# A change to a kernel

A Trainium2 kernel in raw Bass. Each change is traced through the code before it is run; then its result is given, and at the end why.

## The inputs

From the reference program:

~~~python
D_MODEL = 1024
BATCH = 1
SEQ = 256
DEPTH = 2
GRID_W = 64
CTX_LEN = 256
CONV_W = 256
CONV_K = 31
RET_HEADS = 6
RET_DK = 32
RET_DV = 64
RET_W = RET_HEADS * RET_DV
RET_CHUNK = 128
RET_GN_EPS = 1e-5
MLA_HEADS = 6
MLA_Q_RANK = 192
MLA_KV_RANK = 128
MLA_D_NOPE = 64
MLA_D_ROPE = 32
MLA_D_V = 64
MLA_W = MLA_HEADS * MLA_D_V
MLA_SCALE = (MLA_D_NOPE + MLA_D_ROPE) ** -0.5
Q_BLOCK = 128
MIX_W = CONV_W + RET_W + MLA_W
ROPE_DIM = 32
ROPE_PAIRS = ROPE_DIM // 4
ROPE_BASE = 10000.0
N_EXPERTS = 16
N_GROUPS = 4
EXPERTS_PER_GROUP = N_EXPERTS // N_GROUPS
TOP_K = 2
D_EXPERT = 256
EPS = 1e-6
IN_SIZES = (2 * CONV_W, RET_HEADS * RET_DK, RET_HEADS * RET_DK, RET_W, RET_W, RET_W,
            MLA_Q_RANK, MLA_KV_RANK, MLA_D_ROPE)
IN_COLS = 2 * CONV_W + 2 * RET_HEADS * RET_DK + 3 * RET_W + MLA_Q_RANK + MLA_KV_RANK + MLA_D_ROPE
kernel_name = "hymba_conv_retnet_mla_groupmoe_dit"
_drawn_inputs = setup_inputs
def setup_inputs(seed: int = 0) -> dict:
    key = jax.random.key(seed)
    ks = jax.random.split(key, 24)
    f32 = jnp.float32
    def nrm(k, shape, scale):
        return jax.random.normal(k, shape, f32) * scale
    D = D_MODEL
    return {
        "x": nrm(ks[0], (BATCH, SEQ, D), 1.0),
        "c": nrm(ks[1], (BATCH, D), 1.0),
        "ctx": nrm(ks[2], (BATCH, CTX_LEN, D), 1.0),
        "c_ctx": nrm(ks[3], (D,), 1.0),
        "ada_w": nrm(ks[4], (DEPTH, D, 6 * D), 0.5 * D ** -0.5),
        "ada_b": nrm(ks[5], (DEPTH, 6 * D), 0.02),
        "norm1_w": 1.0 + nrm(ks[6], (DEPTH, D), 0.05),
        "norm2_w": 1.0 + nrm(ks[7], (DEPTH, D), 0.05),
        "w_in": nrm(ks[8], (DEPTH, D, IN_COLS), D ** -0.5),
        "conv_dw": nrm(ks[9], (DEPTH, CONV_K, CONV_W), CONV_K ** -0.5),
        "conv_b": nrm(ks[10], (DEPTH, CONV_W), 0.02),
        "conv_ln_w": 1.0 + nrm(ks[11], (DEPTH, CONV_W), 0.05),
        "conv_ln_b": nrm(ks[12], (DEPTH, CONV_W), 0.02),
        "mla_q_norm_w": 1.0 + nrm(ks[13], (DEPTH, MLA_Q_RANK), 0.05),
        "mla_w_uq": nrm(ks[14], (DEPTH, MLA_Q_RANK, MLA_HEADS * (MLA_D_NOPE + MLA_D_ROPE)), MLA_Q_RANK ** -0.5),
        "mla_kv_norm_w": 1.0 + nrm(ks[15], (DEPTH, MLA_KV_RANK), 0.05),
        "mla_w_ukv": nrm(ks[16], (DEPTH, MLA_KV_RANK, MLA_HEADS * (MLA_D_NOPE + MLA_D_V)), MLA_KV_RANK ** -0.5),
        "w_out": nrm(ks[17], (DEPTH, MIX_W, D), MIX_W ** -0.5),
        "router_w": nrm(ks[18], (D, N_EXPERTS), D ** -0.5),
        "router_bias": nrm(ks[19], (N_EXPERTS,), 0.01),
        "moe_w_gate": nrm(ks[20], (DEPTH, N_EXPERTS, D, D_EXPERT), D ** -0.5),
        "moe_w_up": nrm(ks[21], (DEPTH, N_EXPERTS, D, D_EXPERT), D ** -0.5),
        "moe_w_down": nrm(ks[22], (DEPTH, N_EXPERTS, D_EXPERT, D), D_EXPERT ** -0.5),
        "final_norm_w": 1.0 + nrm(ks[23], (D,), 0.05),
    }
def setup_inputs(seed=0):
    import zlib
    import numpy as np
    out = dict(_drawn_inputs(seed))
    spreads = {}
    factors = {'conv_b': 8.0,
     'conv_ln_w': 2.747,
     'conv_ln_b': 5.76,
     'mla_q_norm_w': 8.0,
     'mla_kv_norm_w': 8.0}
    for name, (base, spread) in spreads.items():
        noise = np.random.default_rng([zlib.crc32(name.encode()), seed]).standard_normal(out[name].shape)
        drawn = base * np.exp(spread * noise) if base else spread * noise
        out[name] = __import__('jax').numpy.asarray(drawn.astype(out[name].dtype))
    for name, factor in factors.items():
        out[name] = (out[name] * factor).astype(out[name].dtype)
    return out
~~~

## The kernel

This version passes the check below. Parts that the changes do not touch are left out, as marked.

~~~python
from contextlib import ExitStack
import concourse.bass as bass
from concourse import mybir
P = 128
D = 1024
DEPTH = 2
SEQ = 256
NT = 4
KD = D // P
CONV_W, CONV_K = 256, 31
HEADS, RET_DK, RET_DV = 6, 32, 64
CHUNK_PAD = SEQ + CONV_K - 1
Q_RANK, KV_RANK, D_NOPE, D_ROPE, D_V = 192, 128, 64, 32, 64
# ... lines 14 to 16 left out
N_GROUPS = N_EXPERTS // EPG
EPS, GN_EPS = 1e-6, 1e-5
QKW, VW = 2 * HEADS * RET_DK, HEADS * RET_DV
# ... lines 20 to 22 left out
SLOTS = (N_GROUPS + 1) * GROUP_SLOTS
SLOT_W = D + N_EXPERTS
# ... lines 25 to 30 left out
CONV_U, QK_U, V_U, LAT_U, GF_U, GB_U = range(6)
UNIT_COLS = [(0, 512), (512, QKW), (896, VW), (2048, LATW), (1280, VW), (1664, VW)]
N_WSLOT = 3
SCALE_Q, SHIFT_Q, GATE_Q = 0, 1, 2
MOD_UNITS = [(SHIFT_Q, 0), (SHIFT_Q, 1), (SCALE_Q, 0), (SCALE_Q, 1), (GATE_Q, 0), (GATE_Q, 1)]
def gamma(h):
    return 1.0 - 2.0 ** (-5.0 - h)
# ... lines 38 to 53 left out
        for slot, unit in [(c, ("out", l, c)) for c in range(2)] + \
# ... lines 55 to 63 left out
def build(nc, dram, out):
    units, in_slot, layer_ends, mods = plan()
    unit_at = {u: n for n, u in enumerate(units)}
    mod_at = {m: n for n, m in enumerate(mods)}
    slot_at = {n: (j, ns.index(n)) for j, ns in enumerate(in_slot) for n in ns}
    ada_per_layer = 12
# ... lines 70 to 73 left out
    def before(l, per):
        return sum(per[:l])
    with ExitStack() as ctx:
        def sb(name, shape, dt=F32):
            return ctx.enter_context(nc.sbuf_tensor(name, shape, dt))
        def sem(name):
            return ctx.enter_context(nc.semaphore(name))
        ps = ctx.enter_context(nc.psum_tensor("ps", [P, 8, 512], F32))
        wring = sb("wring", [P, N_WSLOT, 4096])
        x = sb("x", [P, NT, D])
# ... lines 84 to 90 stand in the diff
        v_mla = sb("v_mla", [P, NT, HEADS * D_V])
        o_mla = sb("o_mla", [P, NT, HEADS * D_V])
        stage = sb("stage", [P, 1536])
        tmp = sb("tmp", [P, 768])
        w_uq = sb("w_uq", [P, 2, HEADS * D_QK])
        w_ukv = sb("w_ukv", [P, HEADS * P])
        cqT = sb("cqT", [P, 2, 512])
        ckvT = sb("ckvT", [P, 512])
        sel = sb("sel", [P, 2, P])
        ident = sb("ident", [P, P])
        ones_mean = sb("ones_mean", [P, P])
        rope = sb("rope", [P, 2, 2, D_ROPE])
# ... lines 103 to 121 left out
        tri = sb("tri", [P, P])
# ... lines 123 to 130 left out
        norm_w = work1[:, D:2 * D]
        v_ret = tokens[:, 0:NT * VW].rearrange("p (t n) -> p t n", t=NT)
        gate_act = tokens[:, NT * VW:3 * NT * VW].rearrange("p (f t n) -> p f t n", f=2, t=NT)
# ... lines 134 to 136 left out
        zero_rows = tokens[:, 0:SLOT_W]
        slot_hT = hT_buf[:, :].rearrange("p (b c k n) -> p b c k n", b=2, c=2, k=KD)
# ... lines 139 to 145 stand in the diff
        conv_in = work2[:, 0:2 * 2 * CHUNK_PAD].rearrange("p (c s n) -> p c s n", c=2, s=2)
        conv_sq = work2[:, 0:1024].rearrange("p (c n) -> p c n", c=2)
# ... lines 148 to 153 left out
        qk_tok = stage[:, 0:NT * QKW].rearrange("p (t n) -> p t n", t=NT)
# ... lines 155 to 166 left out
        def unit_view(n):
            kind = units[n][0]
            cols = UNIT_COLS[units[n][2]][1] if kind == "in" else 512
            return wring[:, slot_at[n][0], 0:KD * cols].rearrange("p (k n) -> p k n", k=KD)
        def mod_rows(l, a, u):
            if a == 0:
                held = (v_mla, o_mla)[u // 3][:, :, :].rearrange("p t n -> p (t n)")
                return held[:, u % 3 * 512:u % 3 * 512 + 512]
            if u >= 4:
# ... lines 176 to 181 stand in the diff
        s_small = sem("s_small")
        s_wslot = [sem(f"s_wslot{j}") for j in range(N_WSLOT)]
# ... lines 184 to 191 left out
        s_ada_rows = sem("s_ada_rows")
        s_ada_bc = sem("s_ada_bc")
        s_mod = sem("s_mod")
# ... lines 195 to 201 left out
        s_sig = sem("s_sig")
        s_glu = sem("s_glu")
        s_pad = sem("s_pad")
        s_proj_ps = sem("s_proj_ps")
        s_proj = sem("s_proj")
        s_qk_rope = sem("s_qk_rope")
        s_qkT_ps = sem("s_qkT_ps")
        s_qkT = sem("s_qkT")
# ... lines 210 to 213 left out
        s_latT = sem("s_latT")
# ... lines 215 to 218 left out
        s_csq = sem("s_csq")
        s_cvar_ps = sem("s_cvar_ps")
# ... lines 221 to 226 stand in the diff
        s_retT = sem("s_retT")
        s_retT_ps = sem("s_retT_ps")
# ... lines 229 to 284 left out
        slots = nc.dram_tensor("slots", (SLOTS, SLOT_W), F32, kind="Internal").ap()
        y_slots = nc.dram_tensor("y_slots", (SLOTS, D), F32, kind="Internal").ap()
# ... lines 287 to 293 stand in the diff
            return sum(NORM_TILES[:l]) + (0, 4, 4 + NQ[l])[a] if l < DEPTH else sum(NORM_TILES)
        PROJ_JOBS = [[(u, t) for u in (QK_U, V_U, LAT_U, GF_U, GB_U) for t in range(NT if u < GF_U else NQ[l])]
                     for l in range(DEPTH)]
        per_proj = [len(j) for j in PROJ_JOBS]
        MLA_JOBS = [[("k", h) for h in range(HEADS)] + [("v", t) for t in range(NT)] +
                    [("q", t, half) for t in range(NQ[l]) for half in range(2)] for l in range(DEPTH)]
        per_mla = [len(j) for j in MLA_JOBS]
        ATTN = [[(t, h) for t in range(NQ[l]) for h in range(HEADS)] for l in range(DEPTH)]
# ... lines 302 to 312 left out
        def w_wait(eng, n):
            slot, turn = slot_at[n]
            eng.wait_ge(s_wslot[slot], 16 * (turn + 1))
# ... lines 316 to 327 left out
        def _(sp):
            def load_unit(n):
                u = units[n]
                l = u[1]
                slot, turn = slot_at[n]
                if turn:
                    last = in_slot[slot][turn - 1]
                    if last < layer_ends[0] <= n:
                        sp.wait_ge((s_gu_used, s_gu_used, s_dn_used)[slot], EPG * groups_before(1))
                    else:
                        sp.wait_ge(*freed(last))
                if u[0] == "ada":
                    a, j = u[2], u[3]
                    q, half = MOD_UNITS[j]
# ... lines 342 to 350 left out
                elif u[0] == "in":
                    c0, w = UNIT_COLS[u[2]]
# ... lines 353 to 413 left out
            for l in range(DEPTH):
# ... lines 415 to 427 left out
                for n in range(layer_ends[l - 1] if l else 0, layer_ends[l]):
# ... lines 429 to 433 left out
                    if units[n] == ("ada", l + 1, 0, 1):
                        load_norm_w(l + 1, 0)
# ... lines 436 to 443 stand in the diff
                            (r_bias[:, :], dram["router_bias"].rearrange("(a n) -> a n", a=1).to_broadcast([P, N_EXPERTS])),
                        ):
                            sp.dma_start(dst, src).then_inc(s_const, 16)
                        sp.wait_ge(s_fill, 1)
                        for j in range(SLOTS // P):
                            sp.dma_start(slots[j * P:(j + 1) * P, :], zero_rows).then_inc(s_filled, 16)
# ... lines 450 to 452 left out
            sp.wait_ge(s_mod, len(mods))
            sp.dma_start(norm_w, dram["final_norm_w"].rearrange("(a n) -> a n", a=1).to_broadcast([P, D])).then_inc(s_normw, 16)
            for t in range(2):
                sp.wait_ge(s_final, t + 1)
                sp.dma_start(out[0, t * P:(t + 1) * P, :], h_tok[:, (norm_base(DEPTH, 0) + t) % 2, :]).then_inc(s_out, 16)
# ... lines 458 to 465 stand in the diff
            per = lambda a, b: sum(4 if i < NQ[a] else 2 for i in range(b))
            return sum(per(a, NT) for a in range(l)) + per(l, t)
        @block.tensor
        def _(pe):
            T = nc.tensor
            def modulate(l, a, u):
# ... lines 472 to 474 left out
                if n >= 2:
                    pe.wait_ge(s_ada_rows, n - 1)
                for step in range(2):
                    for strip in range(4):
                        k = 2 * strip + step
                        last = T.matmul(ps[32 * strip:32 * strip + 32, (6 if a and u < 4 else 0) + n % 2, :], c_pad[:, k, :], w[:, k, :],
                                        start=(step == 0), stop=(step == 1),
                                        tile_position=(0, 32 * strip))
                last.then_inc(s_ada_part, 1)
            def broadcast(l, a, u):
                pe.wait_ge(s_ada_rows, ada_at(l, a, u) + 1)
                for s in range(2):
                    if (l, a, u, s) in mod_at:
                        b = mod_at[(l, a, u, s)]
                        if b >= 2:
                            pe.wait_ge(s_mod, b - 1)
# ... lines 491 to 503 left out
            def project_conv(l):
# ... lines 505 to 508 left out
                pe.wait_ge(s_ada_rows, l * ada_per_layer + (6 if l else 4))
                pe.wait_ge(s_mod, mod_at[(l, 0, 4, 0)])
# ... lines 511 to 516 left out
            def project(l, us):
                for i, (u, t) in enumerate(PROJ_JOBS[l]):
# ... lines 519 to 525 left out
                    if i >= 2:
                        pe.wait_ge(s_proj, j - 1)
# ... lines 528 to 531 left out
            def transpose_qk(l):
                for t in range(NT):
                    if t < 2:
                        pe.wait_ge(s_qk_rope, 2 * l + t + 1)
                    else:
                        pe.wait_ge(s_proj, before(l, per_proj) + t + 1)
                        pe.wait_ge(s_qkT, 2 * (NT * l + t - 1))
# ... lines 539 to 543 left out
            def transpose_latents(l):
                pe.wait_ge(s_qkT, 2 * NT * (l + 1))
                for t in range(NT):
                    pe.wait_ge(s_lat_norm, NT * l + t + 1)
                    if t >= 2:
                        pe.wait_ge(s_latT, lat_evacs(l, t - 1))
                    for f, (c0, w) in enumerate(((0, 96), (96, 96), (192, 128), (320, 32))):
                        if f < 2 and t >= NQ[l]:
                            continue
                        last = T.transpose(ps[0:w, 6 + t % 2, f * P:(f + 1) * P], lat_tok[:, t, c0:c0 + w], ident[:, :])
# ... lines 554 to 609 stand in the diff
                for i in range(2):
                    for h in range(HEADS):
                        bank, c0 = RET_BANKS[i][h // 4]
                        c0 += h % 4 * P
                        last = T.transpose(ps[:, bank, c0:c0 + P], retT[:, h, tok(i)], ident[:, :])
                    last.then_inc(s_retT_ps, 1)
            def conv_mean(l):
                for f in range(2):
                    pe.wait_ge(s_mask[f], before(l, per_ret) + HEADS)
# ... lines 619 to 629 left out
            def mla_job(l, i):
                job = MLA_JOBS[l][i]
                j = before(l, per_mla) + i
                bank = 2 + j % 2
# ... lines 634 to 642 left out
                else:
                    _, t, half = job
# ... lines 645 to 664 left out
            def attention(l):
# ... lines 666 to 673 left out
                def scores(i):
                    t, h = items[i]
                    if i >= 2:
                        pe.wait_ge(s_exp, n0 + i - 1)
                    keys = slice(0, 512) if t < 2 else slice(SEQ, 512)
                    T.matmul(ps[:, (n0 + i) % 2, 0:keys.stop - keys.start], qT[:, h, tok(t)], KT[:, h, keys],
                             start=True, stop=True).then_inc(s_score_ps, 1)
# ... lines 681 to 904 left out
            pe.wait_ge(s_cond, 16 * N_COND)
# ... lines 906 to 912 left out
            pe.wait_ge(s_x, 16 * N_X)
            for l in range(DEPTH):
# ... lines 915 to 920 left out
                pe.wait_ge(s_glu, 2 * (l + 1))
                pe.wait_ge(s_sig, 2 * (l + 1))
# ... lines 923 to 928 left out
                for u in (4, 5):
                    modulate(l, 1, u)
# ... lines 931 to 936 stand in the diff
                pe.wait_ge(s_small, 16 * N_SMALL * (l + 1))
                for i in range(10):
# ... lines 939 to 964 left out
        def _(act):
            S = nc.scalar
            steps = [0]
            def chain(ins):
                steps[0] += 1
                ins.then_inc(s_act, 1)
                act.wait_ge(s_act, steps[0])
# ... lines 972 to 983 left out
            def square_sums(l, a, tiles):
                for t in tiles:
# ... lines 986 to 992 left out
                    S.activation(square_junk, x[:, t, :], ACT.Square, accum_out=rstd[:, t:t + 1]).then_inc(s_sumsq, 1)
            def copy_hT(l, a, tiles):
                for t in tiles:
                    i = norm_base(l, a) + t
                    for b in range(2):
# ... lines 998 to 1001 left out
                        S.activation(dst, ps[:, 6 + b, :].rearrange("p (k n) -> p k n", k=4),
                                     ACT.Copy).then_inc(s_hT, 1)
            def project(l, us):
                dst = {QK_U: qk_tok, V_U: v_ret, LAT_U: lat_tok}
                for i, (u, t) in enumerate(PROJ_JOBS[l]):
                    if u not in us:
                        continue
                    j = before(l, per_proj) + i
# ... lines 1010 to 1015 stand in the diff
                    else:
                        S.activation(gate_act[:, u - GF_U, t, :], got, ACT.Silu).then_inc(s_proj, 1)
                    if u == LAT_U:
                        act.wait_ge(s_proj, j + 1)
                        if NT * l + t:
                            act.wait_ge(s_lat_sq, NT * l + t)
                        if t < NQ[l]:
                            chain(S.activation(junk, lat_tok[:, t, 0:Q_RANK], ACT.Square,
# ... lines 1024 to 1026 left out
            def copy_qkT(l):
                for t in range(NT):
# ... lines 1029 to 1031 left out
                    S.activation(qkT[:, f0::2, tok(t)], got[:, f0::2, :], ACT.Copy).then_inc(s_qkT, 1)
                    S.activation(qkT[0:64, f0 + 1::2, tok(t)], got[0:64, f0 + 1::2, :], ACT.Copy).then_inc(s_qkT, 1)
            def copy_latT(l):
                act.wait_ge(s_small, 16 * N_SMALL * (l + 1))
                for t in range(NT):
                    act.wait_ge(s_latT_ps, NT * l + t + 1)
                    bank = 6 + t % 2
                    if t < NQ[l]:
                        for k in range(2):
                            S.activation(cqT[0:96, k, tok(t)], ps[0:96, bank, k * P:(k + 1) * P], ACT.Copy,
                                         scale=q_norm[0:96, k:k + 1]).then_inc(s_latT, 1)
# ... lines 1043 to 1048 stand in the diff
                    act.wait_ge(s_retT_ps, 2 * g + 2)
                    if g:
                        act.wait_ge(s_ret_out, 2 * (g - 1) + i + 1)
                    y = gn_y[:, i, :, :].rearrange("p (f h) n -> p h f n", f=2)
                    for b, (h0, h1) in enumerate(((0, 4), (4, 6))):
                        bank, c0 = RET_BANKS[i][b]
                        S.activation(y[:, h0:h1, :, :],
                                     ps[:, bank, c0:c0 + (h1 - h0) * P].rearrange("p (h f n) -> p h f n", f=2, n=RET_DV),
                                     ACT.Copy).then_inc(s_gn_y, 1)
            def copy_retention(l, s):
                for b in range(3):
                    for f in range(2):
                        act.wait_ge(s_ret_pv[f], before(l, per_ret) + HEADS * s + 2 * (b + 1))
                    S.activation(retT[:, 2 * b:2 * b + 2, :], ps[:, 4 + b, :].rearrange("p (h n) -> p h n", h=2),
                                 ACT.Copy).then_inc(s_retT, 1)
# ... lines 1064 to 1071 left out
            def conv_sq_act(l):
                for c in range(2):
                    act.wait_ge(s_ccent, 2 * l + c + 1)
                    S.activation(conv_sq[:, c, 0:NQ[l] * P], acc[:, c, 0:NQ[l] * P], ACT.Square).then_inc(s_csq, 1)
            def conv_std_act(l):
                act.wait_ge(s_cvar_ps, l + 1)
                S.activation(conv_std[:, 0:NQ[l] * P], ps[:, 1, 0:NQ[l] * P], ACT.Sqrt, bias=eps_col[:, 0:1]).then_inc(s_cstd, 1)
            def conv_out(l):
                for c in range(2):
                    act.wait_ge(s_cnorm, 2 * l + c + 1)
                    S.activation(convT[:, c, 0:NQ[l] * P], acc[:, c, 0:NQ[l] * P], ACT.Silu,
                                 scale=conv_vec[:, c, CONV_K + 1:CONV_K + 2], bias=conv_vec[:, c, CONV_K + 2:CONV_K + 3]).then_inc(s_convT, 1)
            def mla_copy(l, i):
                job = MLA_JOBS[l][i]
                j = before(l, per_mla) + i
                bank = 2 + j % 2
                act.wait_ge(s_mla_ps, j + 1)
                if job[0] == "k":
                    S.activation(KT[0:D_NOPE, job[1], :], ps[0:D_NOPE, bank, :], ACT.Copy).then_inc(s_mla_sb, 1)
                elif job[0] == "v":
                    S.activation(v_mla[:, job[1], :], ps[:, bank, 0:HEADS * D_V], ACT.Copy).then_inc(s_mla_sb, 1)
                else:
                    _, t, half = job
# ... lines 1095 to 1184 left out
            act.wait_ge(s_cond, 16 * N_COND)
            act.wait_ge(s_ones, 1)
            for s in range(2):
                S.activation(c_pad[:, :, s], c_raw[:, s, :], ACT.Silu).then_inc(s_cpad, 1)
            act.wait_ge(s_x, 16 * N_X)
            for l in range(DEPTH):
                square_sums(l, 0, range(NT))
                copy_hT(l, 0, range(NT))
                for j in range(2):
                    act.wait_ge(s_conv_ps, 4 * l + j + 1)
                    S.activation(conv_sig[:, j, 0:NQ[l] * P], ps[:, 2 + j, 0:NQ[l] * P], ACT.Sigmoid).then_inc(s_sig, 1)
                project(l, (QK_U, V_U))
# ... lines 1197 to 1202 stand in the diff
                for i in range(10):
                    mla_copy(l, i)
# ... lines 1205 to 1230 left out
        def _(dve):
            V = nc.vector
            steps = [0]
            def chain(ins):
                steps[0] += 1
                ins.then_inc(s_dve, 1)
                dve.wait_ge(s_dve, steps[0])
            def rows(l, a, u):
# ... lines 1239 to 1241 left out
                V.tensor_tensor(mod_rows(l, a, u), ps[:, (6 if a and u < 4 else 0) + n % 2, :], ada_bias[:, n % 2, :],
                                ALU.add).then_inc(s_ada_rows, 1)
            def bcast(l, a, u):
                q, half = MOD_UNITS[u]
# ... lines 1246 to 1267 left out
            def glu(l):
# ... lines 1269 to 1272 left out
                for c in range(2):
                    V.tensor_tensor(conv_in[:, c, 0:n, CONV_K // 2:CONV_K // 2 + SEQ],
                                    ps[:, c, 0:n * SEQ].rearrange("p (s n) -> p s n", s=n),
                                    conv_sig[:, c, 0:n * SEQ].rearrange("p (s n) -> p s n", s=n),
                                    ALU.mult).then_inc(s_glu, 1)
# ... lines 1278 to 1292 left out
            def rope_qk(l):
                for t in range(2):
                    dve.wait_ge(s_proj, before(l, per_proj) + t + 1)
# ... lines 1296 to 1308 left out
            def taps(l):
                n = NQ[l] // 2
                dve.wait_ge(s_glu, 2 * (l + 1))
                dve.wait_ge(s_small, 16 * N_SMALL * (l + 1))
                for k in range(CONV_K):
                    for c in range(2):
                        i = 2 * (CONV_K * l + k) + c
                        src = conv_in[:, c, 0:n, k:k + SEQ]
                        dst = acc[:, c, 0:n * SEQ].rearrange("p (s n) -> p s n", s=n)
                        if k == 0:
                            V.tensor_scalar(dst, src, dw[:, c, 0:1], conv_vec[:, c, CONV_K:CONV_K + 1], ALU.mult, ALU.add).then_inc(s_taps, 1)
                        else:
                            dve.wait_ge(s_taps, i - 1)
# ... lines 1322 to 1355 stand in the diff
                    dve.wait_ge(s_gn_y, 2 * (g0 + i + 1))
                    chain(V.tensor_reduce(gn_mean[:, i, :], gn_y[:, i, :, :], AX_X, ALU.add))
                    chain(V.tensor_scalar(gn_mean[:, i, :], gn_mean[:, i, :], 1.0 / RET_DV, None, ALU.mult))
                    V.tensor_tensor(gn_y[:, i, :, :], gn_y[:, i, :, :],
                                    gn_mean[:, i, :].rearrange("p (g n) -> p g n", n=1).to_broadcast([P, 12, RET_DV]),
# ... lines 1361 to 1365 left out
                for i in range(2 if stage == 2 else 0):
                    dve.wait_ge(s_gn_rstd, g0 + i + 1)
                    V.tensor_tensor(gn_y[:, i, :, :], gn_y[:, i, :, :],
                                    gn_rstd[:, i, :].rearrange("p (g n) -> p g n", n=1).to_broadcast([P, 12, RET_DV]),
                                    ALU.mult).then_inc(s_gn_norm, 1)
# ... lines 1371 to 1375 left out
            def conv_scale(l):
# ... lines 1377 to 1379 left out
                for c in range(2):
                    V.tensor_tensor(acc[:, c, 0:n], acc[:, c, 0:n], conv_std[:, 0:n], ALU.mult).then_inc(s_cnorm, 1)
# ... lines 1382 to 1431 left out
            def residual(l):
                dve.wait_ge(s_oT_ps, 2 * before(l + 1, NQ))
                for t in range(NQ[l]):
                    for c in range(2):
                        i = 2 * t + c
                        j = 2 * before(l, NQ) + i
                        cols = slice(c * 512, (c + 1) * 512)
# ... lines 1439 to 1446 left out
            def route(l):
                n = NQ[l]
                scr = tmp[:, :]
                at = [0]
# ... lines 1451 to 1506 left out
                rank, over = take([n, N_GROUPS]), take([n, N_GROUPS])
                own = [group_slot[:, j:j + 1, :].to_broadcast([P, n, N_GROUPS]) for j in range(2)]
# ... lines 1509 to 1527 left out
            def experts(l):
# ... lines 1529 to 1567 left out
                if group_passes[l] > N_GROUPS:
                    over = dve.value_load(flags[0:1, 4:5], min_val=0, max_val=1)
                    with dve.If(over > 0):
                        dve.wait_ge(s_over_slot, 32)
                        cols = slot_tok[:, 0, :, D:SLOT_W].rearrange("p c (g e) -> p c e g", g=N_GROUPS)
                        V.tensor_reduce(over_gate, cols, AX_X, ALU.add).then_inc(s_over_gate, 1)
# ... lines 1574 to 1590 left out
            for u in range(4):
                rows(0, 0, u)
# ... lines 1593 to 1595 left out
            dve.wait_ge(s_x, 16 * N_X)
            scale_tiles(0, 0, range(NT))
            for l in range(DEPTH):
# ... lines 1599 to 1604 stand in the diff
                    if l == 0:
                        rows(l, 0, u)
                for u in (4, 5):
# ... lines 1608 to 1613 stand in the diff
                conv_centre(l)
                if RET_PASSES[l] == 2:
# ... lines 1616 to 1637 left out
            for t in range(2):
                i = norm_base(DEPTH, 0) + t
                dve.wait_ge(s_rstd, i + 1)
                V.scalar_tensor_tensor(out=h_tok[:, i % 2, :], in0=x[:, t, :], scalar=rstd[:, t:t + 1],
                                       in1=norm_w, op0=ALU.mult, op1=ALU.mult).then_inc(s_final, 1)
        @block.gpsimd
        def _(pool):
            G = nc.gpsimd
            steps = [0]
            def chain(ins):
                steps[0] += 1
                ins.then_inc(s_pool, 1)
                pool.wait_ge(s_pool, steps[0])
# ... lines 1651 to 1706 left out
            G.memset(ada_bias[:, :, :], 0.0).then_inc(s_bias_zero, 1)
            G.memset(c_pad[:, :, :], 0.0).then_inc(s_ones, 1)
            G.memset(zero_rows, 0.0).then_inc(s_fill, 1)
            for g in range(N_GROUPS):
                G.memset(group_slot[:, 0, g:g + 1], float(g * GROUP_SLOTS))
                G.memset(group_slot[:, 1, g:g + 1], float((N_GROUPS - 1 - g) * GROUP_SLOTS))
            G.memset(ones_mean[:, :], 1.0 / CONV_W)
            G.memset(eps_col[:, :], EPS)
            chain(G.memset(half_neg[:, :], -0.5))
            for l in range(DEPTH):
                norm(l, 0, NT)
                for e0 in (0, CONV_K // 2 + SEQ):
                    last = G.memset(conv_in[:, :, :, e0:e0 + CONV_K // 2], 0.0)
                last.then_inc(s_pad, 1)
                for t in range(NT):
                    pool.wait_ge(s_lat_sq, NT * l + t + 1)
                    if t < NQ[l]:
                        chain(G.tensor_scalar(lat_rstd[:, t, 0:1], lat_sumsq[:, t, 0:1], 1.0 / Q_RANK, EPS, ALU.mult, ALU.add))
                    chain(G.tensor_scalar(lat_rstd[:, t, 1:2], lat_sumsq[:, t, 1:2], 1.0 / KV_RANK, EPS, ALU.mult, ALU.add))
                    v = lat_rstd[:, t, 0 if t < NQ[l] else 1:2]
                    G.tensor_tensor(v, v, half_neg[:, 0:v.shape[-1]], ALU.pow).then_inc(s_lat_rstd, 1)
                pool.wait_ge(s_latT, lat_evacs(l, NT))
                for h in range(1, HEADS):
                    last = G.tensor_copy(KT[D_NOPE:D_QK, h, :], KT[D_NOPE:D_QK, 0, :])
                last.then_inc(s_kr, 1)
                pool.wait_ge(s_kr, l + 1)
                for s in range(RET_PASSES[l]):
                    g0 = 2 * (before(l, RET_PASSES) + s)
                    for i in range(2):
                        pool.wait_ge(s_gn_var, g0 + i + 1)
                        inverse_root(gn_rstd[:, i, :], RET_DV, GN_EPS).then_inc(s_gn_rstd, 1)
# ... lines 1738 to 1749 left out
def _constants():
    import numpy as np
    ident = np.eye(P, dtype=np.float32)
    sel = np.zeros((P, 2, P), np.float32)
# ... lines 1754 to 1764 stand in the diff
    for i in range(2):
        for g2, pos in enumerate((t[i] // 64, t[i] % 64)):
            ang = pos[:, None] * inv
            for b in range(2):
                cols = slice(16 * g2 + 8 * b, 16 * g2 + 8 * b + 8)
                rope[:, i, 0, cols] = np.cos(ang)
# ... lines 1771 to 1777 stand in the diff
def kernel(**inputs):
    import numpy as np
# ... lines 1780 to 1782 left out
    arrays = {name: np.ascontiguousarray(inputs[name]) for name in _INS}
    cols = np.concatenate([np.asarray(inputs["conv_dw"])] +
# ... lines 1785 to 1788 left out
    dram = {name: nc.dram_tensor(f"in_{name}", a.shape, mybir.dt.from_np(a.dtype), kind="ExternalInput").ap()
# ... lines 1790 to 1794 left out
~~~

## The check

Each version is built for the chip and then run in the instruction-level simulator with its race detector on. The run must end, and the outputs must be finite and agree with the reference within bounds. A version can fail by a data race, a semaphore race, a deadlock, NaN or inf, wrong values, a read of memory that it has not written, or a refusal by the build. The simulator fills memory that was never written with NaN and refuses most reads of bytes that still belong to an earlier tile. The race detector takes semaphore waits and drains, with what follows from them, as order. Queue order serves between TensorE's matmuls and transposes, except in the row-tile case below; on another engine it does not order a compute instruction's write after an earlier compute instruction's read, whatever the distance. It also counts as data races, when nothing orders them, two engines on one PSUM bank and 32-partition quadrant, reads included; two matmuls from different row tiles of one tiling mode into one bank and quadrant; and two Pool instructions in which different Q7 cores both read or both write the same 16 partitions, the cores being counted from each operand's start partition. A wait on an engine's compute instruction covers its earlier compute instructions. Most reads of SBUF or PSUM bytes last written under another tensor's name are refused, padding included.

## Change 1, to the kernel above

~~~diff
--- before.py
+++ after.py
@@ -84,7 +84,9 @@
         hT_buf = sb("hT_buf", [P, 4096])
         mod = sb("mod", [P, 3, 2, D])
         work1 = sb("work1", [P, 4096])
-        decay = sb("decay", [P, 2, HEADS, 384])
+        decay = sb("decay", [P, 2, HEADS, SEQ])
+        q_decay = sb("q_decay", [P, 2, 2, SEQ])
+        k_decay = sb("k_decay", [P, 2, 2, HEADS])
         work2 = sb("work2", [P, 2176])
         convT = sb("convT", [P, 2, 512])
         tokens = sb("tokens", [P, 3 * NT * VW])
@@ -139,7 +141,7 @@
         h_tok = work1[:, 2 * D:4 * D].rearrange("p (b n) -> p b n", b=2)
         conv_sig = h_tok[:, :, 0:512]
         qkT = work1[:, 0:2048].rearrange("p (f n) -> p f n", f=4)
-        masked = [half.rearrange("p (f j n) -> p f j n", f=2, j=4) for half in (work1[:, 2048:4096], hT_buf[:, 2048:4096])]
+        masked = [half.rearrange("p (f j n) -> p f j n", f=2, j=2) for half in (work1[:, 2048:3072], hT_buf[:, 2048:3072])]
         qT = work1[0:D_QK, 0:HEADS * 512].rearrange("p (h n) -> p h n", h=HEADS)
         KT = mod[0:D_QK, 0:2, :, :].rearrange("p a b n -> p (a b n)")[:, 0:HEADS * 512].rearrange(
             "p (h n) -> p h n", h=HEADS)
@@ -176,6 +178,9 @@
                 return gate_rows[:, u - 4, :]
             c0 = u * 512 if u < 3 else 2 * NT * VW
             return tokens[:, c0:c0 + 512]
+        k_state = v_mla[:, 0:2, :].rearrange("p a b -> p (a b)")[:, 0:768].rearrange("p (f j n) -> p f j n", f=2, j=2)
+        state = v_mla[:, 2, 0:4 * RET_DV].rearrange("p (a f n) -> p a f n", a=2, f=2)
+        q_state = o_mla[:, :, :].rearrange("p t n -> p (t n)")[:, 512:1536].rearrange("p (a f n) -> p a f n", a=2, f=2)
         s_cond = sem("s_cond")
         s_x = sem("s_x")
         s_const = sem("s_const")
@@ -221,6 +226,10 @@
         s_cstd = sem("s_cstd")
         s_cnorm = sem("s_cnorm")
         s_convT = sem("s_convT")
+        s_k_state = sem("s_k_state")
+        s_q_state = sem("s_q_state")
+        s_state_ps = sem("s_state_ps")
+        s_state = sem("s_state")
         s_ret_ps = sem("s_ret_ps")
         s_mask = [sem("s_mask_f"), sem("s_mask_b")]
         s_ret_pv = [sem("s_ret_pv_f"), sem("s_ret_pv_b")]
@@ -287,7 +296,7 @@
         RET_BANKS = [((7, 0), (5, 0)), ((6, 0), (5, SEQ))]
         MODULATE_AT = [(5, 7, 9, 14), (5, 7, 9, 11)]
         NORM_AT = [[(0, 0, 2), (3, 1, 0), (5, 1, 1), (8, 1, 2)], [(1, 0, 0), (3, 0, 1), (6, 0, 2)]]
-        N_COND, N_X, N_CONST = 3, 3, 7
+        N_COND, N_X, N_CONST = 3, 3, 8
         N_SMALL = 5
         NORM_TILES = [4 + NQ[0], 4 + NQ[1]]
         def norm_base(l, a):
@@ -436,8 +445,9 @@
                     if n == 5:
                         for dst, src in (
                             (rope[:, :, :, :], dram["const_rope"]),
-                            (decay[:, 0, :, :], dram["const_decay"][:, 0, :, :]),
-                            (decay[:, 1, :, :], dram["const_decay"][:, 1, :, :]),
+                            (k_decay[:, :, :, :], dram["const_k_decay"]),
+                            (q_decay[:, :, :, :], dram["const_q_decay"]),
+                            (decay[:, :, :, :], dram["const_decay"]),
                             (rank16[:, :], dram["const_rank"]),
                             (tri[:, :], dram["const_tri"]),
                             (router_w[:, :, :], dram["router_w"].rearrange("(p k) n -> p k n", k=KD)),
@@ -458,8 +468,6 @@
             sp.wait_ge(s_out, 32)
         def tok(t):
             return slice(t * P, (t + 1) * P)
-        def key_tile(s, slot):
-            return 2 + slot if slot < 2 else 2 * s + slot - 2
         def in_group(n):
             return tmp[:, 700:700 + 4 * n].rearrange("p (t g) -> p t g", t=n)
         def lat_evacs(l, t):
@@ -554,56 +562,76 @@
                     last.then_inc(s_latT_ps, 1)
             def retention(l, s):
                 r0 = before(l, per_ret) + s * HEADS
+                ahead = 4 if s == 0 else 2
                 def scores(h0):
                     pair = (h0, h0 + 1)
                     for h in pair:
                         r = r0 + h
-                        if s == 0 and h < 2:
-                            pe.wait_ge((s_glu, s_sig)[h], 2 * (l + 1))
+                        if s == 0 and h < 4:
+                            pe.wait_ge(s_glu, 2 * (l + 1))
+                            pe.wait_ge(s_sig, 2 * (l + 1))
                         elif s == 1 and h < 2:
                             pe.wait_ge((s_ccent, s_cstd)[h], (2 * (l + 1), l + 1)[h])
                         else:
-                            pe.wait_ge(s_mask[0], r - 1)
-                            pe.wait_ge(s_mask[1], r - 1)
-                    slots = range(4) if s == 0 else (2, 3)
-                    for slot in slots:
+                            pe.wait_ge(s_mask[0], r + 1 - ahead)
+                            pe.wait_ge(s_mask[1], r + 1 - ahead)
+                    for slot in range(2):
                         for h in pair:
                             q0, side = 32 * (h % 4), h // 4
-                            bank = 2 * (h % 2) + slot // 2 if s == 0 else h % 2
-                            last = T.matmul(ps[:, bank, slot % 2 * SEQ:(slot % 2 + 1) * SEQ],
-                                            qkT[q0:q0 + 32, 2 + side, tok(key_tile(s, slot))],
+                            last = T.matmul(ps[:, h % ahead, slot * SEQ:(slot + 1) * SEQ],
+                                            qkT[q0:q0 + 32, 2 + side, tok(2 * s + slot)],
                                             qkT[q0:q0 + 32, side, s * SEQ:(s + 1) * SEQ], start=True, stop=True,
                                             tile_position=(q0, 0))
-                            if slot == slots[-1]:
+                            if slot == 1:
                                 last.then_inc(s_ret_ps, 1)
                 def sums(h):
                     r = r0 + h
-                    steps = [(j, j) for j in range(2) if s == 0] + [(2, 3), (3, 2)]
-                    for n, js in enumerate(steps):
-                        for f, j in enumerate(js):
-                            if n == 0:
-                                pe.wait_ge(s_mask[f], r + 1)
-                            cols = slice(0, SEQ) if n < len(steps) - 1 else tok(1 - f)
-                            at = h % 2 * SEQ
+                    at = h % 2 * SEQ
+                    for f in range(2):
+                        pe.wait_ge(s_mask[f], r + 1)
+                    if s == 0:
+                        q0, side = 32 * (h % 4), h // 4
+                        for f in range(2):
+                            T.matmul(ps[RET_DV * f:RET_DV * (f + 1), 4 + h // 2, at:at + SEQ],
+                                     state[q0:q0 + 32, side, f, :], q_state[q0:q0 + 32, side, f, :],
+                                     start=True, stop=False, tile_position=(q0, RET_DV * f))
+                    for n in range(2):
+                        for f in range(2):
+                            j = 1 - n if f else n
+                            cols = tok(1 - f) if n else slice(0, SEQ)
                             last = T.matmul(ps[RET_DV * f:RET_DV * (f + 1), 4 + h // 2, at + cols.start:at + cols.stop],
-                                            v_ret[:, key_tile(s, j), h * RET_DV:(h + 1) * RET_DV], masked[r % 2][:, f, j, cols],
-                                            start=(n == 0), stop=(n == len(steps) - 1), tile_position=(0, RET_DV * f))
-                            if n == len(steps) - 1:
+                                            v_ret[:, 2 * s + j, h * RET_DV:(h + 1) * RET_DV], masked[r % 2][:, f, j, cols],
+                                            start=(s == 1 and n == 0), stop=(n == 1), tile_position=(0, RET_DV * f))
+                            if n == 1:
                                 last.then_inc(s_ret_pv[f], 1)
+                scores(0)
                 if s == 0:
-                    pe.wait_ge(s_ada_rows, l * ada_per_layer + 8)
-                    pe.wait_ge(s_mod, mod_at[(l, 1, 0, 0)])
-                scores(0)
+                    pe.wait_ge(s_state, 2 * (l + 1))
+                    pe.wait_ge(s_q_state, 2 * (l + 1))
+                    scores(2)
                 if s == 0:
                     pe.wait_ge(s_proj, before(l + 1, per_proj))
                     pe.wait_ge(s_latT, lat_evacs(l, NT))
                 else:
                     pe.wait_ge(s_gn_y, 4 * (before(l, RET_PASSES) + s))
                 for h in range(0, HEADS, 2):
-                    if h + 2 < HEADS:
-                        scores(h + 2)
+                    if h + ahead < HEADS:
+                        scores(h + ahead)
                     sums(h)
                     sums(h + 1)
+            def context_state(l):
+                pe.wait_ge(s_latT, lat_evacs(l, NT))
+                pe.wait_ge(s_proj, before(l, per_proj) + 2 * NT)
+                pe.wait_ge(s_k_state, 2 * (l + 1))
+                for side, heads in enumerate((range(4), range(4, HEADS))):
+                    for f in range(2):
+                        for j in range(2):
+                            for h in heads:
+                                q0 = 32 * (h % 4)
+                                last = T.matmul(ps[q0:q0 + 32, 7, (2 * side + f) * RET_DV:(2 * side + f + 1) * RET_DV],
+                                                k_state[:, f, j, 32 * h:32 * h + 32], v_ret[:, 2 + j, h * RET_DV:(h + 1) * RET_DV],
+                                                start=(j == 0), stop=(j == 1), tile_position=(0, q0))
+                last.then_inc(s_state_ps, 1)
             def turn_retention(l, s):
                 g = before(l, RET_PASSES) + s
                 pe.wait_ge(s_retT, 3 * (g + 1))
@@ -931,6 +959,7 @@
                 project(l, (LAT_U, GF_U, GB_U))
                 transpose_latents(l)
                 pe.wait_ge(s_const, 16 * N_CONST)
+                context_state(l)
                 retention(l, 0)
                 conv_mean(l)
                 turn_retention(l, 0)
@@ -1010,6 +1039,8 @@
                     act.wait_ge(s_proj_ps, j + 1)
                     if l == 0 and u == V_U and t == 0:
                         act.wait_ge(s_filled, 16 * (SLOTS // P + 2))
+                    if u == LAT_U and t == 0:
+                        act.wait_ge(s_k_state, 2 * (l + 1))
                     got = ps[:, 4 + j % 2, 0:UNIT_COLS[u][1]]
                     if u in dst:
                         S.activation(dst[u][:, t, :], got, ACT.Copy).then_inc(s_proj, 1)
@@ -1043,6 +1074,12 @@
                     S.activation(ckvT[:, tok(t)], ps[:, bank, 2 * P:3 * P], ACT.Copy,
                                  scale=kv_norm[:, 0:1]).then_inc(s_latT, 1)
                     S.activation(KT[D_NOPE:D_QK, 0, tok(t)], ps[0:D_ROPE, bank, 3 * P:4 * P], ACT.Copy).then_inc(s_latT, 1)
+            def copy_state(l):
+                act.wait_ge(s_state_ps, l + 1)
+                for side, n in ((0, P), (1, 64)):
+                    S.activation(state[0:n, side, :, :],
+                                 ps[0:n, 7, side * P:(side + 1) * P].rearrange("p (f n) -> p f n", f=2),
+                                 ACT.Copy).then_inc(s_state, 1)
             def groupnorm_in(l, s):
                 g = before(l, RET_PASSES) + s
                 for i in range(2):
@@ -1197,6 +1234,7 @@
                 copy_qkT(l)
                 project(l, (LAT_U, GF_U, GB_U))
                 copy_latT(l)
+                copy_state(l)
                 copy_retention(l, 0)
                 groupnorm_in(l, 0)
                 conv_sq_act(l)
@@ -1322,34 +1360,38 @@
                             V.scalar_tensor_tensor(out=dst, in0=src, scalar=dw[:, c, k:k + 1], in1=dst,
                                                    op0=ALU.mult, op1=ALU.add).then_inc(s_taps, 1)
             def masks(l, s):
-                k = RET_DK ** -0.5
+                ahead = 4 if s == 0 else 2
                 for h in range(HEADS):
                     r = before(l, per_ret) + s * HEADS + h
                     dve.wait_ge(s_ret_ps, r + 1)
-                    far = [gamma(h) ** P, gamma(HEADS - 1 - h) ** P]
-                    def own(slot):
-                        bank = 2 * (h % 2) + slot // 2 if s == 0 else h % 2
-                        return ps[:, bank, slot % 2 * SEQ:(slot % 2 + 1) * SEQ]
-                    def decayed(f, slot, cols, t0, scale):
+                    def decayed(f, slot, cols, t0):
                         n = cols.stop - cols.start
-                        return V.scalar_tensor_tensor(out=masked[r % 2][:, f, slot, cols], in0=own(slot)[:, cols],
-                                                      scalar=float(scale * k), in1=decay[:, f, h, t0:t0 + n],
+                        c0 = slot * SEQ + cols.start
+                        return V.scalar_tensor_tensor(out=masked[r % 2][:, f, slot, cols], in0=ps[:, h % ahead, c0:c0 + n],
+                                                      scalar=float(RET_DK ** -0.5), in1=decay[:, f, h, t0:t0 + n],
                                                       op0=ALU.mult, op1=ALU.mult)
                     whole = slice(0, SEQ)
                     if r >= 2:
                         dve.wait_ge(s_ret_pv[0], r - 1)
-                    if s == 0:
-                        decayed(0, 0, whole, P, far[0])
-                        decayed(0, 1, whole, P, 1.0)
-                    decayed(0, 2, whole, 0, 1.0)
-                    decayed(0, 3, slice(P, SEQ), 0, 1.0).then_inc(s_mask[0], 1)
+                    decayed(0, 0, whole, 0)
+                    decayed(0, 1, slice(P, SEQ), 0).then_inc(s_mask[0], 1)
                     if r >= 2:
                         dve.wait_ge(s_ret_pv[1], r - 1)
-                    if s == 0:
-                        decayed(1, 0, whole, 0, 1.0)
-                        decayed(1, 1, whole, 0, far[1])
-                    decayed(1, 3, whole, P, 1.0)
-                    decayed(1, 2, slice(0, P), SEQ, 1.0).then_inc(s_mask[1], 1)
+                    decayed(1, 1, whole, 0)
+                    decayed(1, 0, slice(0, P), P).then_inc(s_mask[1], 1)
+            def keys_for_state(l):
+                dve.wait_ge(s_proj, before(l, per_proj) + NT)
+                for f in range(2):
+                    V.tensor_tensor(k_state[:, f, :, :].rearrange("p j (h n) -> p j h n", h=HEADS),
+                                    qk_tok[:, 2:4, VW // 2:VW].rearrange("p j (h n) -> p j h n", h=HEADS),
+                                    k_decay[:, f, :, :].rearrange("p j (h n) -> p j h n", n=1).to_broadcast([P, 2, HEADS, RET_DK]),
+                                    ALU.mult).then_inc(s_k_state, 1)
+            def queries_for_state(l):
+                dve.wait_ge(s_qkT, 2 * NT * (l + 1))
+                for side, n in ((0, P), (1, 64)):
+                    V.tensor_tensor(q_state[0:n, side, :, :],
+                                    qkT[0:n, side, 0:SEQ].rearrange("p (f n) -> p f n", f=1).to_broadcast([n, 2, SEQ]),
+                                    q_decay[0:n, side, :, :], ALU.mult).then_inc(s_q_state, 1)
             def groupnorm(l, s, stage):
                 g0 = 2 * (before(l, RET_PASSES) + s)
                 for i in range(2 if stage == 0 else 0):
@@ -1599,6 +1641,7 @@
                 glu(l)
                 dve.wait_ge(s_const, 16 * N_CONST)
                 rope_qk(l)
+                keys_for_state(l)
                 if l:
                     dve.wait_ge(s_x2, before(l, NQ))
                 for u in (4, 5):
@@ -1608,6 +1651,7 @@
                     bcast(l, 0, u)
                 for u in (4, 5):
                     rows(l, 1, u)
+                queries_for_state(l)
                 norm_latents(l)
                 taps(l)
                 masks(l, 0)
@@ -1754,11 +1798,20 @@
     for s in range(2):
         sel[s::32, s, :] = 1.0
     p = np.arange(P)[:, None, None].astype(np.float64)
-    n = np.arange(384)[None, None, :]
+    n = np.arange(SEQ)[None, None, :]
     g = gamma(np.arange(HEADS, dtype=np.float64))[None, :, None]
-    fwd, bwd = n - p, p + SEQ - n
+    fwd, bwd = n - p, p + P - n
     decay = np.stack([np.where(fwd >= 0, g ** np.maximum(fwd, 0), 0.0),
                       np.where(bwd >= 0, g[:, ::-1] ** np.maximum(bwd, 0), 0.0)], axis=1).astype(np.float32)
+    heads = np.arange(HEADS, dtype=np.float64)
+    j = np.arange(SEQ).reshape(2, P).T[:, :, None].astype(np.float64)
+    k_decay = np.stack([gamma(heads) ** (SEQ - j), gamma(heads[::-1]) ** j], axis=1) * RET_DK ** -0.5
+    q_decay = np.zeros((P, 2, 2, SEQ))
+    i = np.arange(SEQ, dtype=np.float64)
+    for h in range(HEADS):
+        rows = slice(32 * (h % 4), 32 * (h % 4) + 32)
+        q_decay[rows, h // 4, 0] = gamma(h) ** i
+        q_decay[rows, h // 4, 1] = gamma(HEADS - 1 - h) ** (SEQ - i)
     t = np.arange(SEQ).reshape(2, P)
     inv = 10000.0 ** (-np.arange(8, dtype=np.float64) / 8)
     rope = np.zeros((P, 2, 2, D_ROPE), np.float32)
@@ -1771,7 +1824,9 @@
                 rope[:, i, 1, cols] = np.sin(ang) * (1 if b else -1)
     rank = np.broadcast_to(np.arange(N_EXPERTS, 0, -1, dtype=np.float32), (P, N_EXPERTS)).copy()
     tri = np.triu(np.ones((P, P), np.float32), 1) / CONV_W
-    return {"const_ident": ident, "const_tri": tri, "const_sel": sel, "const_decay": decay, "const_rope": rope, "const_rank": rank}
+    return {"const_ident": ident, "const_tri": tri, "const_sel": sel, "const_decay": decay,
+            "const_k_decay": k_decay.astype(np.float32), "const_q_decay": q_decay.astype(np.float32),
+            "const_rope": rope, "const_rank": rank}
 _INS = ["x", "c", "ctx", "c_ctx", "ada_w", "ada_b", "norm1_w", "norm2_w", "w_in",
         "mla_w_uq", "mla_kv_norm_w", "mla_w_ukv", "w_out", "router_w", "router_bias", "moe_w_gate",
         "moe_w_up", "moe_w_down", "final_norm_w"]
~~~

### Trace

1. Hunks in order.
- `decay` shrinks to [P,2,6,256]; `q_decay` [P,2,2,256] and `k_decay` [P,2,2,6] are new.
- `masked` goes from four key slots to two.
- `k_state` and `state` are views in `v_mla`; `q_state` is a view in `o_mla`.
- Four semaphores are added; `N_CONST` becomes 8 with a new DMA list; `key_tile` goes.
- PE: `retention` is rewritten (banks `h % ahead`, a state matmul in `sums`, two waits removed). `context_state` is added on bank 7.
- ACT: a `s_k_state` wait before the first LAT evacuation; `copy_state`.
- DVE: `masks` is rewritten; `keys_for_state` and `queries_for_state` are added.
- The constants are rebuilt.

2. Constants and space. The DMA list holds rope, k_decay, q_decay, decay, rank16, tri, router_w and r_bias: 8 transfers, matching `N_CONST`. Per partition, decay was 4608 words; the new three take 3072+1024+24 = 4120. Space falls. `j` is [128,2,1], so the stacked `k_decay` is [128,2,2,6], as allocated. DVE waits `s_const` before `rope_qk`, so before every new use.

3. Do the factored decays match the old ones? Old forward, context tile 0: gamma^(128+n-p) times gamma^128 = gamma^(256+n-p). New: gamma^(256-j) times gamma^i, equal at j=p. Old forward tile 1: 128+n-p; new with j=128+p: the same. Old backward tile 0: p+256-n; new: j + 256-i, equal. Old backward tile 1: p+256-n plus 128, equal at j=128+p. The scale sits once in `k_decay`. Own blocks: backward is now p+128-n; slot 1 at t0=0 gives 128+p-n, and slot 0 at t0=128 gives p-n with the zero mask. Forward slot 1 starts at column 128 with t0=0, also right. The largest slice ends at 256. Values agree.

4. Views. `k_state` is 2·2·192 = 768 words, `v_mla` words 0–767. `state` is 256 words at 768–1023. `q_state` is 1024 words, `o_mla` 512–1535. They also hold mod rows: `v_mla` has (l,0,0..2), `o_mla` 512–1535 has (l,0,4..5). Could a row be overwritten before its broadcast reads it? `keys_for_state` waits `s_proj` for the four QK tiles, which lie behind normalisation that uses rows 0–3. `queries_for_state` follows `bcast(l, 0, u)` for u=4,5, which consumes the PE broadcast of those rows. Both orders hold, as far as the printed placement shows.

5. The later owner. `v_mla` is refilled by `S.activation(v_mla[:, job[1], :], ...)` after `s_mla_ps`, a PE increment behind all pass-0 `sums`, hence behind every read of `k_state` and `state`. `o_mla` is filled by attention, later still. Bytes keep their tensor's name. For side 1, `state` and `q_state` are written on partitions 0–63 only; heads 4 and 5 read q0=0 and 32 only. No unwritten read.

6. `keys_for_state` reads `qk_tok[:, 2:4, 192:384]`, the unrotated context keys. Can ACT overwrite them with latents? The definition of `lat_tok` is left out, but the new wait `s_k_state >= 2*(l+1)` stands before the first LAT evacuation and the two multiplies give two increments a layer. DVE reaches them needing what `glu(l)` waits for, QK jobs and constants, so that wait does not close a cycle.

7. `queries_for_state` waits `s_qkT >= 8*(l+1)`; `copy_qkT` gives two increments for each of four tiles. It runs before `norm_latents`; `copy_qkT` comes on ACT before the LAT jobs. PE's exact place for `transpose_qk` is left out, but ACT's order puts the copy ahead of latents, and nothing printed makes it need a later DVE step.

8. `context_state`: head h writes quadrant h%4 of bank 7, columns (2·side+f)·64. In a quadrant, j=0 starts and j=1 adds before f changes, so a later start only clears the bits of finished groups. The Trainium skill's PSUM page says the clear covers bank × written quadrant and leaves data. Bank 7 was last read by `copy_latT`; the `s_latT` wait covers it. The last increment covers earlier PE work. `copy_state` gives two increments, and PE waits 2(l+1) before `sums`. Group norm reuses bank 7 only in `turn_retention`, after that.

9. Removed waits: `s_ada_rows >= 12l+8` and `s_mod`. `rows(l,1,4)` and `rows(l,1,5)` read banks 0 and 1, which `scores(0)` now writes before waiting `s_q_state`. Is that a bank race? `transpose_latents` runs earlier on PE and waits `s_lat_norm` for all tiles. By name and by DVE order that comes from `norm_latents`, printed after both `rows` and `bcast`; a wait covers earlier instructions of its engine. The increment line itself is left out. On that reading the removed waits are redundant.

10. Score banks. Pass 0: heads 0–3 take banks 0–3 after both `s_glu` and `s_sig`. Head 4 takes bank 0 and waits `s_mask >= r-3`, exactly head 0's mask; head 5 likewise. Pass 1 keeps r-1 with two banks. Slot 1 gives one `s_ret_ps` per head, in head order. At h=0, `scores(4)` waits for masks 0 and 1; those need their own scores, already issued by `scores(0)`, and in layer 1 also `s_ret_pv` r-1, i.e. the previous pass's heads. Mask 2 waits for head 0's sums, issued next. No cycle. `masked` is 1024 words, and its old readers are finished through `s_ret_pv`.

11. `sums` in pass 0. State matmul: K=32, M=64, N=256, tile (32·(h%4), 64f), `start=True`; then value matmuls on all 128 rows add over the same columns and the trimmed half. Heads h and h+1 share bank 4+h//2, and head h+1's start clears bits only after head h's group ended. Values are right.

12. Row tiles: head 0's state matmul (rows 0–31) and head 1's (rows 32–63) write bank 4, the same quadrants, in one tiling mode. Is there order? The `s_mask` wait for head 1 does not imply head 0's sums, since mask r+1 waits for pv of head r-1. What separates them is head 0's two value matmuls per f, which occupy all four row groups and so belong to a different tiling mode. A state matmul and a value matmul are not two row tiles of one mode, so queue order joins state 0 → value 0 → state 1. The tensor engine page says MATMULs start and end in program order; the PSUM page excepts different row tiles at once. The full-row matmuls between make the pair consecutive rather than concurrent. This closes by that chain, with some doubt over how the detector treats mixed modes.

13. `q_state` and `k_state` operands: SBUF inputs starting at partition 0, at most three free dimensions. Legal for VectorE.

14. No fault is found. The riskiest access is head h+1's state matmul in the bank of head h; the line that closes it is the value matmul with `tile_position=(0, RET_DV * f)` between them. Second is `scores(0)` on banks 0 and 1, closed by the `s_lat_norm` wait. Forecast: the change passes, a data race being the main alternative.

Verdict before the run: it passes the check (chance of passing: 72 in 100).

### Result

The version failed with a data race.

~~~text
PsumBankConflict: PSUM bank conflict (core 0): PE WRITE(ps) and the earlier PE WRITE(ps) both use PSUM bank 4, partitions 0-31, and nothing orders them: the earlier instruction is PE instruction #369 and engine PE is only synchronized with PE instructions through #360. PSUM collision: two Tensor Engine matmuls from different row tiles (stationary operands at SBUF partitions 0 and 32, tiling mode 32x64) write the same PSUM bank quadrant (partitions 0-63 and 0-63) without ordering. The PE array runs different row tiles of one tiling mode concurrently; on trn2 this is NRT error 1004 (PSUM_COLLISION) at 4 or more fp32 columns per matmul and silently wrong sums at 1-2 columns.
Prior Instruction I-947 :  PE Matmult wait:S[s_mask_b]>=1 out=[dt.float32@ps_set+2048:[[4096, 64], [1, 256]]] in=[dt.float32@o_mla_set+512:[[1536, 32], [1, 256]], dt.float32@v_mla_set+768:[[1536, 32], [1, 64]]] start_tensor_calc=True stop_tensor_calc=False tile_size=(32, 64) tile_position=(0, 0) 
Current Instruction I-955 :  PE Matmult wait:S[s_mask_b]>=2 out=[dt.float32@ps_set+2304:[[4096, 64], [1, 256]]] in=[dt.float32@o_mla_set+49664:[[1536, 32], [1, 256]], dt.float32@v_mla_set+49920:[[1536, 32], [1, 64]]] start_tensor_calc=True stop_tensor_calc=False tile_size=(32, 64) tile_position=(32, 0) 
~~~

## Trying a fix

The message pairs two state matmuls of `sums`. I-947, the earlier one, is head 0, f=0: element 2048 of `ps`, bank 4, row tile 0. I-955 is head 1, f=0: element 2304, the same bank, row tile 32. Both have tile size (32, 64) and write partitions 0-63. The change brought this in with `tile_position=(q0, RET_DV * f)`. Step 12 saw the pair but took the full-row value matmuls between as order. They give queue order only, which does not serve across row tiles of one tiling mode, and the `s_mask` wait of head 1 does not cover head 0's sums: PE is synchronized through #360, before #369. Heads 2 and 3, and 4 and 5, share banks likewise. A repair can supply a completion wait before each odd head's state matmul; `s_ret_pv[f] >= r` counts the previous head's last value matmul.

~~~diff
--- before.py
+++ after.py
@@ -593,4 +593,6 @@
                         q0, side = 32 * (h % 4), h // 4
                         for f in range(2):
+                            if h % 2:
+                                pe.wait_ge(s_ret_pv[f], r)
                             T.matmul(ps[RET_DV * f:RET_DV * (f + 1), 4 + h // 2, at:at + SEQ],
                                      state[q0:q0 + 32, side, f, :], q_state[q0:q0 + 32, side, f, :],
~~~

Before head h each `s_ret_pv[f]` stands at r once all issued sums are done, so the wait covers head h-1's state matmul and cannot deadlock. It covers all three head pairs in both layers. No increment, buffer or value changes. The risk left is a fault that this stop hid: the layer 1 reuse of `v_mla` and `o_mla`, the removed waits before `scores(0)`, or a left-out user of banks 0 to 7. The arithmetic agreed in the trace, so a pass is likely. Chance of passing: 83 in 100.

The patched version passed the check.

The pass confirms that the completion wait before each odd head's state matmul orders the paired row tiles, and that no further fault shows in the simulator; the patched version was not run on a chip. It cures the fault and keeps the factored state. The odd head's state matmuls now wait for the previous head's value matmuls too, which is more than the reported pair needs. An increment on the even head's state matmuls could serve instead, untried.

## Why change 1 failed

The check lets queue order serve between TensorE's matmuls and transposes except across row tiles of one tiling mode, and the rule goes by bank and quadrant, so disjoint columns of one bank do not help. The Trainium skill's PSUM page leaves the synchronisation of row tiles to software.

Before the change every matmul in `sums` had `tile_position=(0, RET_DV * f)`, one row tile, so queue order was enough for two heads in one bank.

On a chip: not run. The PSUM page confirms the hazard for concurrent row tiles. Whether the full-row matmuls between would keep these two apart stays open.

The trace in hindsight. Step 12 went wrong. It named the very pair and saw that the mask wait does not cover head 0, then closed on "queue order joins state 0 → value 0 → state 1". That assumed, unchecked, that a matmul in another tiling mode between them restores order.

The printed check says "except in the row-tile case below", and nothing in it makes an intervening matmul count as a wait. The lines `tile_position=(q0, RET_DV * f)` and `4 + h // 2`, against a wait that covers only masks, were enough to forecast the race.

Step 14 then called that value matmul the line that closes the access. Row-tiled `scores` put the two heads of each pair in separate banks, which the new state matmuls in `sums` do not.

To carry over. When a matmul on a row tile of its own is added, look for another row tile of the same tiling mode writing the same PSUM bank and quadrant, and require a wait that covers the earlier write or an explicit drain between them; disjoint columns and full-row matmuls between them did not serve in this check.
